# A change to a kernel

A Trainium2 kernel in Tile for eight cores. Each change is traced through the code before it is run; then its result is given, and at the end why.

## The inputs

From the reference program:

~~~python
D_MODEL = 1024
BATCH = 1
SEQ = 2048
DEPTH = 1
CHUNK = 64
POOL_WIDTH = D_MODEL // 2
POOL_GROUPS = 4
POOL_GROUP_DIM = POOL_WIDTH // POOL_GROUPS
POOL_WINDOWS = (2, 4, 8, 16)
CONV_WIDTH = D_MODEL // 2
CONV_K = 31
D_FF = 4 * D_MODEL
IN_COLS = POOL_WIDTH + 2 * CONV_WIDTH + 2 * D_MODEL
EPS = 1e-6
kernel_name = "hybrid_pool_conformer_conv_gated_block"
_drawn_inputs = setup_float32
def setup_float32(seed: int = 0) -> dict:
    key = jax.random.key(0)
    ks = jax.random.split(key, 20)
    L, D = DEPTH, D_MODEL
    nrm = lambda k, shape, fan_in: jax.random.normal(k, shape, jnp.float32) * (fan_in ** -0.5)
    gain = lambda k, shape: 1.0 + 0.05 * jax.random.normal(k, shape, jnp.float32)
    return {
        "x": jax.random.normal(ks[0], (BATCH, SEQ, D), jnp.float32),
        "norm_mix_pre": gain(ks[1], (L, D)),
        "w_in": nrm(ks[2], (L, D, IN_COLS), D),
        "pool_w": nrm(ks[3], (L, POOL_GROUPS, POOL_GROUP_DIM, POOL_GROUP_DIM), POOL_GROUP_DIM),
        "pool_scale": gain(ks[4], (L, POOL_WIDTH)),
        "w_pool_out": nrm(ks[5], (L, POOL_WIDTH, D), POOL_WIDTH),
        "conv_w": nrm(ks[6], (L, CONV_K, CONV_WIDTH), CONV_K),
        "conv_b": 0.02 * jax.random.normal(ks[7], (L, CONV_WIDTH), jnp.float32),
        "conv_ln_g": gain(ks[8], (L, CONV_WIDTH)),
        "conv_ln_b": 0.02 * jax.random.normal(ks[9], (L, CONV_WIDTH), jnp.float32),
        "w_conv_out": nrm(ks[10], (L, CONV_WIDTH, D), CONV_WIDTH),
        "w_o": nrm(ks[11], (L, D, D), D),
        "norm_mix_post": gain(ks[12], (L, D)),
        "norm_mlp_pre": gain(ks[13], (L, D)),
        "w_up": nrm(ks[14], (L, D, D_FF), D),
        "w_down": nrm(ks[15], (L, D_FF, D), D_FF),
        "norm_mlp_post": gain(ks[16], (L, D)),
    }
def setup_float32(seed=0):
    import zlib
    import numpy as np
    out = dict(_drawn_inputs(seed))
    spreads = {}
    factors = {'conv_b': 3.583, 'conv_ln_b': 6.818}
    for name, (base, spread) in spreads.items():
        noise = np.random.default_rng([zlib.crc32(name.encode()), seed]).standard_normal(out[name].shape)
        drawn = base * np.exp(spread * noise) if base else spread * noise
        out[name] = __import__('jax').numpy.asarray(drawn.astype(out[name].dtype))
    for name, factor in factors.items():
        out[name] = (out[name] * factor).astype(out[name].dtype)
    return out
def setup_inputs():
    return {k: jnp.asarray(v).astype(jnp.bfloat16) for k, v in setup_float32(0).items()}
~~~

## The kernel

This version passes the check below. Lines that stand in the diff are not repeated here, as marked.

~~~python
# ... lines 1 to 3 stand in the diff
BF = mybir.dt.bfloat16
F32 = mybir.dt.float32
ACT = mybir.ActivationFunctionType
ALU = mybir.AluOpType
D = 1024
S = 2048
R = 256
H = 32
# ... lines 12 to 26 stand in the diff
    out = outs[0]
    x = ins["x"]
    pid_s = nc.sync.partition_id()
# ... lines 30 to 46 stand in the diff
        def seq(name, shape, dt_):
            n = mybir.dt.size(dt_)
            for d_ in shape[1:]:
                n *= d_
            t = at(name, shape, dt_, eoff[0])
            eoff[0] += (n + 31) // 32 * 32
# ... lines 53 to 77 stand in the diff
            nc.sync.dma_start(out=t[:], in_=src)
            return t
# ... lines 80 to 175 stand in the diff
            wn = 2 << g
            tmp = sp.tile([128, 16], F32, name="ptmp")
            nc.gpsimd.tensor_tensor(tmp[:], cur[:, H:H + 16], cst[:, 1 + g * 16:17 + g * 16], ALU.mult)
# ... lines 179 to 313 stand in the diff
                inc = cc.remote_dma_broadcast_einops(every[:], res[:, rt, :], remote_sem=recv, repeat="R p f -> S p R f")
                cc.wait_inc(recv, inc, acquire=[every[:]])
            o = out[0, :, :].rearrange("(r t p) f -> t p r f", r=8, t=2)
            nc.sync.dma_start(out=o[rt], in_=every[:])
~~~

## The check

Each version is built for the chip and then run in the instruction-level simulator with its race detector on. The run must end, and the outputs must be finite and agree with the reference within bounds. A version can fail by a data race, a semaphore race, a deadlock, NaN or inf, wrong values, a read of memory that it has not written, or a refusal by the build. The simulator fills memory that was never written with NaN and refuses most reads of bytes that still belong to an earlier tile. Tile gives a tile its slot at its first write; tiles of one tag take their slots in the order in which the code first writes them, while other ready work may be reordered; a deadlock over slots is found when the kernel is built. The race detector takes semaphore waits and drains, with what follows from them, as order. Queue order serves between TensorE's matmuls and transposes, except in the row-tile case below; on another engine it does not order a compute instruction's write after an earlier compute instruction's read, whatever the distance. It also counts as data races, when nothing orders them, two engines on one PSUM bank and 32-partition quadrant, reads included; two matmuls from different row tiles of one tiling mode into one bank and quadrant; and two Pool instructions in which different Q7 cores both read or both write the same 16 partitions, the cores being counted from each operand's start partition. A wait on an engine's compute instruction covers its earlier compute instructions. Most reads of SBUF or PSUM bytes last written under another tensor's name are refused, padding included.

## Change 1, to the kernel above

~~~diff
--- before.py
+++ after.py
@@ -1,3 +1,4 @@
+import contextlib
 import numpy as np
 import concourse.bass as bass
 from concourse import mybir
@@ -12,15 +13,18 @@
 RH = R + H
 FF = 4096
 EPS = 1e-6
+KB = 1024
+VW = 284
 def input_shard_spec():
     return {}
 def _consts():
-    t = np.zeros((8, 128, 65), np.float32)
+    t = np.zeros((8, 128, 97), np.float32)
     for c in range(8):
         t[c, :, 0] = 0.0 if c == 0 else 1.0
         for g, w in enumerate((2, 4, 8, 16)):
             for i in range(16):
                 t[c, :, 1 + g * 16 + i] = 1.0 / min(c * R + i + 1, w)
+        t[c, :, 65:97] = np.tile(np.eye(32, dtype=np.float32), (4, 1))
     return t
 def kernel(tc, ins, outs):
     nc = tc.nc
@@ -30,17 +34,12 @@
     pid_a = nc.scalar.partition_id()
     cst_d = nc.inline_tensor(_consts(), name="cst_tab")
     idn_d = nc.inline_tensor(np.eye(128, dtype=np.float32), name="idn_tab")
-    import contextlib
     with contextlib.ExitStack() as ctx:
         cp = ctx.enter_context(tc.sbuf_pool(name="cp", bufs=1))
         sp = ctx.enter_context(tc.sbuf_pool(name="sp", bufs=2))
-        KB = 1024
         A0, B0, C0, D0, E0 = 0, 56 * KB, 72 * KB, 88 * KB, 136 * KB
         offs = {}
         def at(name, shape, dt_, off):
-            n = 1
-            for d_ in shape[1:]:
-                n *= d_
             offs[name] = off
             return cp.tile(shape, dt_, name=name, tag=name, offset=off)
         eoff = [E0]
@@ -53,25 +52,21 @@
             return t
         ps = ctx.enter_context(tc.psum_pool(name="ps", bufs=4))
         pn = ctx.enter_context(tc.psum_pool(name="pn", bufs=2))
+        def pst(name, dt_=F32):
+            return ps.tile([128, 512], dt_, name=name, tag="mm")
         xa = seq("xa", [128, 2, D], BF)
         xh = seq("xh", [H, D], BF)
+        cst = seq("cst", [128, 97], F32)
+        idf = seq("idf", [128, 128], F32)
+        idb = seq("idb", [128, 128], BF)
+        g1r = seq("g1r", [8, 128], BF)
+        nc.gpsimd.dma_start(out=idf[:], in_=idn_d[:, :])
         nc.sync.dma_start(out=xa[:, 0, :], in_=x[0, bass.ds(pid_s * R, 128), :])
-        nc.scalar.dma_start(out=xh[:], in_=x[0, bass.ds((pid_a * R + (S - H)) % S, H), :])
-        nc.sync.dma_start(out=xa[:, 1, :], in_=x[0, bass.ds(pid_s * R + 128, 128), :])
-        cst = seq("cst", [128, 65], F32)
+        nc.scalar.dma_start(out=xa[:, 1, :], in_=x[0, bass.ds(pid_a * R + 128, 128), :])
+        nc.gpsimd.dma_start(out=g1r[:], in_=ins["norm_mix_pre"][0, :].rearrange("(r p) -> r p", p=128))
+        nc.sync.dma_start(out=xh[:], in_=x[0, bass.ds((pid_s * R + (S - H)) % S, H), :])
         nc.scalar.dma_start(out=cst[:], in_=cst_d[bass.ds(pid_a, 1), :, :].rearrange("o p f -> (o p) f"))
-        idf = seq("idf", [128, 128], F32)
-        nc.gpsimd.dma_start(out=idf[:], in_=idn_d[:, :])
-        idb = seq("idb", [128, 128], BF)
-        nc.vector.tensor_copy(idb[:], idf[:])
-        vrow = seq("vrow", [32, 128], BF)
-        for nm, r0, n in (("norm_mix_pre", 0, 8), ("norm_mlp_pre", 8, 8), ("pool_scale", 16, 4),
-                          ("conv_b", 20, 4), ("conv_ln_g", 24, 4), ("conv_ln_b", 28, 4)):
-            nc.gpsimd.dma_start(out=vrow[r0:r0 + n, :], in_=ins[nm][0, :].rearrange("(r p) -> r p", p=128))
-        cwr = seq("cwr", [124, 128], BF)
-        nc.gpsimd.dma_start(out=cwr[:], in_=ins["conv_w"][0, :, :].rearrange("k (c p) -> (k c) p", p=128))
-        pw = seq("pw", [128, 4, 128], BF)
-        nc.gpsimd.dma_start(out=pw[:], in_=ins["pool_w"][0, :, :, :].rearrange("g c d -> c g d"))
+        nc.scalar.preload_act_table(ACT.Sigmoid)
         w_in = ins["w_in"][0, :, :].rearrange("(k p) n -> p k n", p=128)
         def wload(src, k, n, nm, off):
             t = at(nm, [128, k, n], BF, off)
@@ -80,96 +75,145 @@
         glu_w = []
         for c in range(2):
             t = at(f"wglu{c}", [128, 8, 2, 256], BF, A0 + 8 * KB * c)
-            for h in range(2):
+            for h in (1, 0):
                 nc.sync.dma_start(out=t[:, :, h, :], in_=w_in[:, :, 512 + h * 512 + c * 256: 512 + h * 512 + c * 256 + 256])
             glu_w.append(t)
+        cwr = seq("cwr", [128, 4, 32], BF)
+        nc.gpsimd.memset(cwr[:], 0.0)
+        cw = ins["conv_w"]
+        nc.gpsimd.dma_start(out=cwr[0:16, 1:4, :], in_=cw[0, 0:3, :].rearrange("j (G c) -> G j c", c=32))
+        for q in range(1, 8):
+            nc.gpsimd.dma_start(out=cwr[16 * q:16 * q + 16, :, :], in_=cw[0, 4 * q - 1:4 * q + 3, :].rearrange("j (G c) -> G j c", c=32))
+        vrow = seq("vrow", [24, 128], BF)
+        for nm, r0, n in (("pool_scale", 0, 4), ("conv_b", 4, 4), ("conv_ln_g", 8, 4), ("conv_ln_b", 12, 4), ("norm_mlp_pre", 16, 8)):
+            nc.scalar.dma_start(out=vrow[r0:r0 + n, :], in_=ins[nm][0, :].rearrange("(r p) -> r p", p=128))
         wpool = wload(w_in[:, :, 0:512], 8, 512, "wpool", A0 + 16 * KB)
-        wg = [wload(w_in[:, :, 1536 + 512 * i: 1536 + 512 * (i + 1)], 8, 512, f"wg{i}", A0 + (24 + 8 * i) * KB) for i in range(4)]
+        pw = seq("pw", [128, 4, 128], BF)
+        wg = [wload(w_in[:, :, 1536 + 512 * i: 1536 + 512 * (i + 1)], 8, 512, f"wg{i}", A0 + (24 + 8 * i) * KB) for i in range(2)]
+        nc.scalar.dma_start(out=pw[:], in_=ins["pool_w"][0, :, :, :].rearrange("g c d -> c g d"))
+        wg += [wload(w_in[:, :, 1536 + 512 * i: 1536 + 512 * (i + 1)], 8, 512, f"wg{i}", A0 + (24 + 8 * i) * KB) for i in range(2, 4)]
         wpo = wload(ins["w_pool_out"][0, :, :].rearrange("(k p) n -> p k n", p=128), 4, 1024, "wpo", B0)
         wco = wload(ins["w_conv_out"][0, :, :].rearrange("(k p) n -> p k n", p=128), 4, 1024, "wco", B0 + 8 * KB)
         w_o = ins["w_o"][0, :, :].rearrange("(k p) n -> p k n", p=128)
         wo = [wload(w_o[:, 4 * i:4 * i + 4, :], 4, 1024, f"wo{i}", C0 + 8 * KB * i) for i in range(2)]
         w_up = ins["w_up"][0, :, :].rearrange("(k p) n -> p k n", p=128)
-        wup = [wload(w_up[:, :, 512 * i:512 * (i + 1)], 8, 512, f"wup{i}", D0 + 8 * KB * i if i < 6 else A0 + 8 * KB * (i - 6)) for i in range(2)]
+        def load_up(i):
+            off = D0 + 8 * KB * i if i < 6 else A0 + 8 * KB * (i - 6)
+            return wload(w_up[:, :, 512 * i:512 * (i + 1)], 8, 512, f"wup{i}", off)
+        wup = [load_up(i) for i in range(5)]
         gpost = seq("gpost", [128, D], BF)
         nc.gpsimd.dma_start(out=gpost[:], in_=ins["norm_mix_post"][0:1, :].to_broadcast([128, D]))
         gmlp = seq("gmlp", [128, D], BF)
         nc.gpsimd.dma_start(out=gmlp[:], in_=ins["norm_mlp_post"][0:1, :].to_broadcast([128, D]))
-        mhalf = seq("mhalf", [128, 2], F32)
-        nc.gpsimd.memset(mhalf[:], -0.5)
         ones = seq("ones", [128, 128], BF)
-        nc.gpsimd.memset(ones[:], 1.0)
-        vT = seq("vT", [128, 32], F32)
-        pt = ps.tile([128, 512], BF, name="pt", tag="mm")
-        nc.tensor.transpose(pt[:, :32], vrow[:], idb[:32, :32])
-        nc.vector.tensor_copy(vT[:], pt[:, :32])
-        cwT = seq("cwT", [128, 124], F32)
-        pt2 = ps.tile([128, 512], BF, name="pt2", tag="mm")
-        nc.tensor.transpose(pt2[:, :124], cwr[:], idb[:124, :124])
-        nc.vector.tensor_copy(cwT[:], pt2[:, :124])
-        def rstd_of(ss, n, nm, np_=128, w=1):
-            ms = sp.tile([128, 2], F32, name=nm + "_ms", tag="ms")
-            nc.vector.tensor_scalar(ms[:np_, :w], ss, 1.0 / n, EPS, ALU.mult, ALU.add)
-            rs = sp.tile([128, 2], F32, name=nm + "_rs", tag="rs")
-            nc.gpsimd.tensor_tensor(rs[:np_, :w], ms[:np_, :w], mhalf[:np_, :w], ALU.pow)
+        nc.vector.memset(ones[:], 1.0)
+        mhalf = seq("mhalf", [128, 256], F32)
+        nc.vector.memset(mhalf[:], -0.5)
+        onf = seq("onf", [128, 128], F32)
+        nc.vector.memset(onf[:], 1.0)
+        warm = at("warm", [128, 512], BF, D0 + 40 * KB)
+        nc.vector.memset(warm[:], 0.0)
+        nc.vector.tensor_copy(idb[:], idf[:])
+        pw0 = pst("pwarm")
+        for i in range(14):
+            nc.tensor.matmul(pw0[:], lhsT=ones[:], rhs=warm[:], start=True, stop=True)
+        def pow_half(dst, src, w):
+            nc.gpsimd.tensor_tensor(dst, src, mhalf[:src.shape[0], :w], ALU.pow)
+        def small(nm):
+            return sp.tile([128, 1], F32, name=nm, tag=nm)
+        hT = seq("hT", [128, 8, RH], BF)
+        dgs = [seq(f"dg{i}", [128, 128], BF) for i in range(3)]
+        g1T = seq("g1T", [128, 8], F32)
+        ptg = pst("ptg", BF)
+        nc.tensor.transpose(ptg[:, :8], g1r[:], idb[:8, :8])
+        ss = [small(f"ss{i}") for i in range(4)]
+        junk = sp.tile([128, D], BF, name="junk", tag="junk", bufs=1)
+        nc.scalar.activation(junk[:], xa[:, 1, :], ACT.Square, accum_out=ss[1][:])
+        junk = sp.tile([128, D], BF, name="junk", tag="junk", bufs=1)
+        nc.vector.tensor_tensor_reduce(junk[:], xa[:, 0, :], xa[:, 0, :], 1.0, 0.0, ALU.mult, ALU.add, ss[0][:])
+        junk = sp.tile([128, D], BF, name="junk", tag="junk", bufs=1)
+        nc.scalar.activation(junk[:H, :512], xh[:, 512:], ACT.Square, accum_out=ss[3][:H, :])
+        def diag_of(i, n):
+            ms = small(f"ms{i}")
+            nc.vector.tensor_scalar(ms[:n, :], ss[i][:n, :], 1.0 / D, EPS, ALU.mult, ALU.add)
+            rs = small(f"rs{i}")
+            pow_half(rs[:n, :], ms[:n, :], 1)
             return rs
-        hT = seq("hT", [128, 8, RH], BF)
-        parts = [(xh[:, :], H, 0), (xa[:, 0, :], 128, H), (xa[:, 1, :], 128, H + 128)]
-        diags = []
-        for i, (xt, n, c0) in enumerate(parts):
-            ss = sp.tile([128, 1], F32, name=f"ss{i}")
-            junk = sp.tile([128, D], BF, name=f"junk{i}", tag="junk", bufs=1)
-            if i == 1:
-                nc.vector.tensor_tensor_reduce(junk[:n, :], xt, xt, 1.0, 0.0, ALU.mult, ALU.add, ss[:n, :])
+        rs0 = diag_of(0, 128)
+        nc.vector.tensor_scalar(dgs[0][:], idb[:], rs0[:], None, ALU.mult)
+        rs1 = diag_of(1, 128)
+        nc.vector.tensor_scalar(dgs[1][:], idb[:], rs1[:], None, ALU.mult)
+        junk = sp.tile([128, D], BF, name="junk", tag="junk", bufs=1)
+        nc.vector.tensor_tensor_reduce(junk[:H, :512], xh[:, :512], xh[:, :512], 1.0, 0.0, ALU.mult, ALU.add, ss[2][:H, :])
+        nc.vector.tensor_tensor(ss[2][:H, :], ss[2][:H, :], ss[3][:H, :], ALU.add)
+        rs2_ = diag_of(2, H)
+        nc.vector.tensor_scalar(dgs[2][:H, :H], idb[:H, :H], rs2_[:H, :], cst[:H, 0:1], ALU.mult, ALU.mult)
+        nc.vector.tensor_copy(g1T[:], ptg[:, :8])
+        pTs = []
+        for k in range(8):
+            if k % 4 == 0:
+                pTa = pn.tile([128, D], F32, name="pTa", tag="nat")
+                pTs += [pTa[:, 0:512], pTa[:, 512:1024]]
+            elif k % 4 > 1:
+                pTs.append(pst("pT")[:])
+        for k in range(8):
+            for i in (0, 1):
+                nc.tensor.matmul(pTs[k][:, H + 128 * i:H + 128 * i + 128], lhsT=xa[:, i, k * 128:(k + 1) * 128], rhs=dgs[i][:], start=True, stop=True)
+        for k in range(8):
+            nc.tensor.matmul(pTs[k][:, 0:H], lhsT=xh[:, k * 128:(k + 1) * 128], rhs=dgs[2][:H, :H], start=True, stop=True)
+            if k % 2 == 0:
+                nc.vector.tensor_scalar(hT[:, k, :], pTs[k][:, :RH], g1T[:, k:k + 1], None, ALU.mult)
             else:
-                nc.scalar.activation(junk[:n, :], xt, ACT.Square, accum_out=ss[:n, :])
-            rs = rstd_of(ss[:n, :], D, f"n1_{i}", n)
-            dg = seq(f"dg{i}", [128, 128], BF)
-            if i == 0:
-                nc.vector.tensor_scalar(dg[:n, :n], idb[:n, :n], rs[:n, 0:1], cst[:n, 0:1], ALU.mult, ALU.mult)
-            else:
-                nc.vector.tensor_scalar(dg[:n, :n], idb[:n, :n], rs[:n, 0:1], None, ALU.mult)
-            diags.append(dg)
-        for k in range(8):
-            p = ps.tile([128, 512], F32, name="pT", tag="mm")
-            for i, (xt, n, c0) in enumerate(parts):
-                nc.tensor.matmul(p[:, c0:c0 + n], lhsT=xt[:, k * 128:(k + 1) * 128], rhs=diags[i][:n, :n], start=True, stop=True)
-            if k % 2 == 0:
-                nc.vector.tensor_scalar(hT[:, k, :], p[:, :RH], vT[:, k:k + 1], None, ALU.mult)
-            else:
-                nc.scalar.activation(hT[:, k, :], p[:, :RH], ACT.Copy, scale=vT[:, k:k + 1])
+                nc.scalar.activation(hT[:, k, :], pTs[k][:, :RH], ACT.Copy, scale=g1T[:, k:k + 1])
         def mm(p, w, rhs, nk):
             for k in range(nk):
                 nc.tensor.matmul(p, lhsT=w(k), rhs=rhs(k), start=(k == 0), stop=(k == nk - 1))
         v = seq("v", [128, 4, RH], BF)
+        vs = seq("vs", [128, 4, R], BF)
         for ct in range(4):
             w = glu_w[ct // 2]
             cs = slice((ct % 2) * 128, (ct % 2) * 128 + 128)
-            pg = ps.tile([128, 512], F32, name="pg", tag="mm")
+            pg = pst("pg")
             mm(pg[:, :RH], lambda k: w[:, k, 1, cs], lambda k: hT[:, k, :], 8)
-            sg = sp.tile([128, RH], BF, name="sg")
+            sg = sp.tile([128, RH], BF, name="sg", tag="bh", bufs=4)
             nc.scalar.activation(sg[:], pg[:, :RH], ACT.Sigmoid)
-            pa = ps.tile([128, 512], F32, name="pa", tag="mm")
+            pa = pst("pa")
             mm(pa[:, :RH], lambda k: w[:, k, 0, cs], lambda k: hT[:, k, :], 8)
             nc.vector.tensor_tensor(v[:, ct, :], pa[:, :RH], sg[:], ALU.mult)
-        dgs = [at(f"dgs{i}", [128, 31, 128], BF, D0 + (16 + 8 * i) * KB) for i in range(4)]
-        for ct in range(4):
-            for k in range(31):
-                j = k * 4 + ct
-                if k % 2:
-                    nc.gpsimd.tensor_scalar(dgs[ct][:, k, :], idb[:], cwT[:, j:j + 1], None, ALU.mult)
+        vT = seq("vT", [128, 24], F32)
+        pt = pst("pt", BF)
+        nc.tensor.transpose(pt[:, :24], vrow[:], idb[:24, :24])
+        nc.tensor.transpose(pt[:, 128:256], cwr[:].rearrange("p j c -> p (j c)"), idb[:])
+        nc.vector.tensor_copy(vT[:], pt[:, :24])
+        wq = seq("wq", [128, 128], BF)
+        nc.vector.tensor_copy(wq[:], pt[:, 128:256])
+        msk = seq("msk", [128, 32], BF)
+        nc.vector.tensor_copy(msk[:], cst[:, 65:97])
+        V = seq("V", [128, 4, 4, VW], BF)
+        sga = seq("sga", [128, 8, R], BF)
+        sgb = seq("sgb", [128, 8, R], BF)
+        wst = at("wst", [128, 128, 32], BF, D0 + 40 * KB)
+        for h in range(4):
+            hs = slice(32 * h, 32 * h + 32)
+            nc.gpsimd.tensor_tensor(wst[:, hs, :], msk[:, None, :].to_broadcast([128, 32, 32]),
+                                    wq[:, hs, None].to_broadcast([128, 32, 32]), ALU.mult)
+        for g in range(4):
+            for j in range(4):
+                o_, i_ = V[32 * j:32 * j + 32, g, :, :], v[32 * g:32 * g + 32, :, 1 + j:1 + j + VW]
+                if j == 3:
+                    nc.scalar.copy(o_, i_)
                 else:
-                    nc.vector.tensor_scalar(dgs[ct][:, k, :], idb[:], cwT[:, j:j + 1], None, ALU.mult)
+                    nc.vector.tensor_copy(o_, i_)
         pooled = seq("pooled", [128, 4, R], BF)
         for g in range(4):
-            pu = ps.tile([128, 512], F32, name="pu", tag="mm")
+            pu = pst("pu")
             mm(pu[:, :RH], lambda k: wpool[:, k, g * 128:(g + 1) * 128], lambda k: hT[:, k, :], 8)
-            u = sp.tile([128, RH], F32, name="u")
+            u = sp.tile([128, RH], F32, name="u", tag="f1k", bufs=6)
             nc.scalar.copy(u[:], pu[:, :RH])
             cur, lo = u, 0
             for j in range(g + 1):
                 sh = 1 << j
-                nxt = sp.tile([128, RH], F32, name=f"ws{j}", tag="ws")
+                nxt = sp.tile([128, RH], F32, name=f"ws{j}", tag="f1k", bufs=6)
                 lo += sh
                 nc.gpsimd.tensor_tensor(nxt[:, lo:], cur[:, lo:], cur[:, lo - sh:RH - sh], ALU.add)
                 cur = nxt
@@ -179,135 +223,178 @@
             nc.gpsimd.tensor_tensor(pooled[:, g, 0:16], tmp[:], u[:, H:H + 16], ALU.subtract)
             nc.vector.scalar_tensor_tensor(pooled[:, g, 16:], cur[:, H + 16:], 1.0 / wn, u[:, H + 16:], ALU.mult, ALU.subtract)
         mixed = seq("mixed", [128, 4, R], BF)
-        vc = seq("vc", [128, 4, R], F32)
         vcb = seq("vcb", [128, 4, R], BF)
         vsq = seq("vsq", [128, 4, R], BF)
-        sga = seq("sga", [128, 8, R], BF)
-        sgb = seq("sgb", [128, 8, R], BF)
         def gates(dst, half, ts):
             for t in ts:
-                pgt = ps.tile([128, 512], F32, name="pgt", tag="mm")
+                pgt = pst("pgt")
                 w = wg[half * 2 + t // 4]
                 mm(pgt[:, :R], lambda k: w[:, k, (t % 4) * 128:(t % 4) * 128 + 128], lambda k: hT[:, k, H:], 8)
                 nc.scalar.activation(dst[:, t, :], pgt[:, :R], ACT.Sigmoid)
         gates(sga, 0, range(8))
         for ct in range(4):
-            pc = ps.tile([128, 512], F32, name="pc", tag="mm")
-            for k in range(31):
-                nc.tensor.matmul(pc[:, :R], lhsT=dgs[ct][:, k, :], rhs=v[:, ct, 2 + k:2 + k + R], start=(k == 0), stop=(k == 30))
-            nc.vector.tensor_scalar(vc[:, ct, :], pc[:, :R], vT[:, 20 + ct:21 + ct], None, ALU.add)
-            nc.vector.tensor_copy(vcb[:, ct, :], vc[:, ct, :])
-            nc.scalar.activation(vsq[:, ct, :], vc[:, ct, :], ACT.Square)
+            pc = pst("pc")
+            for q in range(8):
+                for g in range(4):
+                    nc.tensor.matmul(pc[32 * g:32 * g + 32, :R], lhsT=wst[:, q * 16 + ct * 4 + g, :], rhs=V[:, g, ct, 4 * q:4 * q + R],
+                                     start=(q == 0), stop=(q == 7), tile_position=(0, 32 * g))
+            nc.scalar.activation(vsq[:, ct, :], pc[:, :R], ACT.Square, bias=vT[:, 4 + ct:5 + ct])
+            nc.vector.tensor_scalar(vcb[:, ct, :], pc[:, :R], vT[:, 4 + ct:5 + ct], None, ALU.add)
         for g in range(4):
-            pm = ps.tile([128, 512], F32, name="pm", tag="mm")
+            pm = pst("pm")
             nc.tensor.matmul(pm[:, :R], lhsT=pw[:, g, :], rhs=pooled[:, g, :], start=True, stop=True)
-            nc.scalar.activation(mixed[:, g, :], pm[:, :R], ACT.Copy, scale=vT[:, 16 + g:17 + g])
-        mA = seq("mA", [128, 8, R], BF)
-        for t in range(8):
-            pA = ps.tile([128, 512], F32, name="pA", tag="mm")
-            mm(pA[:, :R], lambda k: wpo[:, k, t * 128:(t + 1) * 128], lambda k: mixed[:, k, :], 4)
-            nc.vector.tensor_tensor(mA[:, t, :], pA[:, :R], sga[:, t, :], ALU.mult)
-        wup += [wload(w_up[:, :, 512 * i:512 * (i + 1)], 8, 512, f"wup{i}", D0 + 8 * KB * i if i < 6 else A0 + 8 * KB * (i - 6)) for i in range(2, 8)]
-        st = ps.tile([128, 512], F32, name="st", tag="mm")
-        for rt in range(2):
-            rs_ = slice(rt * 128, rt * 128 + 128)
-            for ct in range(4):
-                nc.tensor.matmul(st[:, rt:rt + 1], lhsT=vcb[:, ct, rs_], rhs=ones[:, 0:1], start=(ct == 0), stop=(ct == 3))
-            for ct in range(4):
-                nc.tensor.matmul(st[:, 2 + rt:3 + rt], lhsT=vsq[:, ct, rs_], rhs=ones[:, 0:1], start=(ct == 0), stop=(ct == 3))
+            nc.scalar.activation(mixed[:, g, :], pm[:, :R], ACT.Copy, scale=vT[:, g:g + 1])
+        st = pst("st")
+        for ct in range(4):
+            nc.tensor.matmul(st[:, 0:R], lhsT=ones[:], rhs=vcb[:, ct, :], start=(ct == 0), stop=(ct == 3))
+        for ct in range(4):
+            nc.tensor.matmul(st[:, R:2 * R], lhsT=ones[:], rhs=vsq[:, ct, :], start=(ct == 0), stop=(ct == 3))
+        mu = seq("mu", [128, R], F32)
+        lrs = seq("lrs", [128, R], F32)
+        var = sp.tile([128, R], F32, name="var", tag="f1k", bufs=6)
+        nc.scalar.activation(var[:], st[:, 0:R], ACT.Square, scale=1.0 / 512)
+        nc.vector.tensor_scalar(mu[:], st[:, 0:R], 1.0 / 512, None, ALU.mult)
+        nc.vector.scalar_tensor_tensor(var[:], st[:, R:2 * R], 1.0 / 512, var[:], ALU.mult, ALU.subtract)
+        nc.vector.tensor_scalar(var[:], var[:], 0.0, EPS, ALU.max, ALU.add)
+        pow_half(lrs[:], var[:], R)
         gates(sgb, 1, range(8))
-        mu = seq("mu", [128, 2], F32)
-        nc.vector.tensor_scalar(mu[:], st[:, 0:2], 1.0 / 512, None, ALU.mult)
-        mu2 = seq("mu2", [128, 2], F32)
-        nc.vector.tensor_tensor(mu2[:], mu[:], mu[:], ALU.mult)
-        var = seq("var", [128, 2], F32)
-        nc.vector.scalar_tensor_tensor(var[:], st[:, 2:4], 1.0 / 512, mu2[:], ALU.mult, ALU.subtract)
-        nc.vector.tensor_scalar(var[:], var[:], 0.0, EPS, ALU.max, ALU.add)
-        lrs = seq("lrs", [128, 2], F32)
-        nc.gpsimd.tensor_tensor(lrs[:], var[:], mhalf[:], ALU.pow)
-        lmr = seq("lmr", [128, 2], F32)
-        nc.vector.tensor_tensor(lmr[:], mu[:], lrs[:], ALU.mult)
-        onf = seq("onf", [128, 128], F32)
-        nc.gpsimd.memset(onf[:], 1.0)
-        pb = ps.tile([128, 512], F32, name="pb", tag="mm")
-        bc = seq("bc", [128, 512], F32)
-        for q, src in ((0, lrs), (1, lmr)):
-            for rt in range(2):
-                df = sp.tile([128, 128], F32, name="df")
-                nc.vector.tensor_scalar(df[:], idf[:], src[:, rt:rt + 1], None, ALU.mult)
-                nc.tensor.matmul(pb[:, q * 256 + rt * 128: q * 256 + rt * 128 + 128], lhsT=onf[:], rhs=df[:], start=True, stop=True)
-        nc.vector.tensor_copy(bc[:], pb[:])
-        vs = seq("vs", [128, 4, R], BF)
-        for ct in range(4):
-            t1 = sp.tile([128, R], F32, name="ln1", tag="ln")
-            t2 = t3 = t1
-            nc.vector.tensor_tensor(t1[:], vc[:, ct, :], bc[:, 0:256], ALU.mult)
-            nc.vector.tensor_tensor(t2[:], t1[:], bc[:, 256:512], ALU.subtract)
-            nc.vector.tensor_scalar(t3[:], t2[:], vT[:, 24 + ct:25 + ct], vT[:, 28 + ct:29 + ct], ALU.mult, ALU.add)
-            t4 = sp.tile([128, R], BF, name="ln4")
-            nc.scalar.activation(t4[:], t3[:], ACT.Sigmoid)
-            nc.vector.tensor_tensor(vs[:, ct, :], t3[:], t4[:], ALU.mult)
+        cen = []
+        for ct in range(4):
+            t1 = sp.tile([128, R], F32, name="cen", tag="f1k", bufs=6)
+            nc.vector.tensor_tensor(t1[:], vcb[:, ct, :], mu[:], ALU.subtract)
+            cen.append(t1)
+        for ct in range(4):
+            yl = sp.tile([128, R], BF, name="yl", tag="bh", bufs=4)
+            nc.vector.tensor_tensor(yl[:], cen[ct][:], lrs[:], ALU.mult)
+            t4 = sp.tile([128, R], BF, name="ln4", tag="bh", bufs=4)
+            nc.scalar.activation(t4[:], yl[:], ACT.Sigmoid, scale=vT[:, 8 + ct:9 + ct], bias=vT[:, 12 + ct:13 + ct])
+            nc.vector.tensor_scalar(yl[:], yl[:], vT[:, 8 + ct:9 + ct], vT[:, 12 + ct:13 + ct], ALU.mult, ALU.add)
+            nc.vector.tensor_tensor(vs[:, ct, :], yl[:], t4[:], ALU.mult)
+        wup += [load_up(i) for i in range(5, 8)]
         mg = seq("mg", [128, 8, R], BF)
         for t in range(8):
-            pB = ps.tile([128, 512], F32, name="pB", tag="mm")
+            pA = pst("pA")
+            mm(pA[:, :R], lambda k: wpo[:, k, t * 128:(t + 1) * 128], lambda k: mixed[:, k, :], 4)
+            nc.vector.tensor_tensor(mg[:, t, :], pA[:, :R], sga[:, t, :], ALU.mult)
+        for t in range(8):
+            pB = pst("pB")
             mm(pB[:, :R], lambda k: wco[:, k, t * 128:(t + 1) * 128], lambda k: vs[:, k, :], 4)
-            t5 = sp.tile([128, R], BF, name="mb")
+            t5 = sp.tile([128, R], BF, name="mb", tag="bh", bufs=4)
             nc.vector.tensor_tensor(t5[:], pB[:, :R], sgb[:, t, :], ALU.mult)
-            nc.vector.tensor_tensor(mg[:, t, :], t5[:], mA[:, t, :], ALU.add)
-        x1 = at("x1", [128, 2, D], F32, offs["vc"])
+            nc.vector.tensor_tensor(mg[:, t, :], t5[:], mg[:, t, :], ALU.add)
+        w_dn = ins["w_down"][0, :, :].rearrange("(k p) n -> p k n", p=128)
+        wdn = [wload(w_dn[:, 4 * i:4 * i + 4, :], 4, 1024, f"wdn{i}", [A0 + 16 * KB, A0 + 24 * KB, A0 + 32 * KB, A0 + 40 * KB, A0 + 48 * KB, B0, B0 + 8 * KB][i]) for i in range(7)]
+        x1 = at("x1", [128, 2, D], F32, offs["pooled"])
+        x1b = at("x1b", [128, 2, D], BF, offs["v"])
         h2T = at("h2T", [128, 8, R], BF, offs["hT"])
-        for rt in range(2):
+        bc2 = seq("bc2", [128, R], F32)
+        ups = at("ups", [128, 32, R], BF, offs["V"])
+        rs_o = [None, None]
+        def mean_sq(sa, sb, nm):
+            ms = small(nm)
+            nc.vector.tensor_scalar(sa[:], sa[:], 1.0 / D, EPS, ALU.mult, ALU.add)
+            nc.vector.tensor_scalar(ms[:], sb[:], 1.0 / D, sa[:], ALU.mult, ALU.add)
+            rs = sp.tile([128, 1], F32, name=nm + "r", tag=nm + "r")
+            pow_half(rs[:], ms[:], 1)
+            return rs
+        def oproj(rt):
             po = pn.tile([128, D], F32, name="po", tag="nat")
-            for h in range(2):
+            sq = [small("ssa"), small("ssb")]
+            for h in range(2):
+                hs = slice(h * 512, h * 512 + 512)
                 for k in range(8):
-                    nc.tensor.matmul(po[:, h * 512:(h + 1) * 512], lhsT=mg[:, k, rt * 128:(rt + 1) * 128],
-                                     rhs=wo[k // 4][:, k % 4, h * 512:(h + 1) * 512], start=(k == 0), stop=(k == 7))
-            ss = sp.tile([128, 1], F32, name="sso")
-            junk = sp.tile([128, D], BF, name="junko", tag="junk", bufs=1)
-            nc.scalar.activation(junk[:], po[:], ACT.Square, accum_out=ss[:])
-            rs = rstd_of(ss[:], D, "n2")
-            nc.vector.scalar_tensor_tensor(x1[:, rt, :], po[:], rs[:, 0:1], gpost[:], ALU.mult, ALU.mult)
-            nc.gpsimd.tensor_tensor(x1[:, rt, :], x1[:, rt, :], xa[:, rt, :], ALU.add)
-            ss2 = sp.tile([128, 1], F32, name="ss2")
-            junk = sp.tile([128, D], BF, name="junkp", tag="junk", bufs=1)
-            nc.scalar.activation(junk[:], x1[:, rt, :], ACT.Square, accum_out=ss2[:])
-            rs2 = rstd_of(ss2[:], D, "n3")
-            h2 = sp.tile([128, D], BF, name="h2")
-            nc.vector.tensor_scalar(h2[:], x1[:, rt, :], rs2[:, 0:1], None, ALU.mult)
-            for k2 in range(2):
+                    nc.tensor.matmul(po[:, hs], lhsT=mg[:, k, rt * 128:(rt + 1) * 128], rhs=wo[k // 4][:, k % 4, hs], start=(k == 0), stop=(k == 7))
+                jk = sp.tile([128, D], BF, name="junk", tag="junk", bufs=1)
+                nc.scalar.activation(jk[:, :512], po[:, hs], ACT.Square, accum_out=sq[h][:])
+                nc.vector.tensor_tensor(x1[:, rt, hs], po[:, hs], gpost[:, hs], ALU.mult)
+            rs_o[rt] = mean_sq(sq[0], sq[1], f"mso{rt}")
+            for h in range(2):
+                hs = slice(h * 512, h * 512 + 512)
+                nc.vector.scalar_tensor_tensor(x1b[:, rt, hs], x1[:, rt, hs], rs_o[rt][:], xa[:, rt, hs], ALU.mult, ALU.add)
+        def trans(rt):
+            for h in range(2):
                 p = ps.tile([128, 4, 128], BF, name="p2T", tag="mm")
                 for k in range(4):
-                    nc.tensor.transpose(p[:, k, :], h2[:, (k2 * 4 + k) * 128:(k2 * 4 + k + 1) * 128], idb[:])
-                for k in range(4):
-                    kk = k2 * 4 + k
-                    if k % 2:
-                        nc.scalar.activation(h2T[:, kk, rt * 128:(rt + 1) * 128], p[:, k, :], ACT.Copy, scale=vT[:, 8 + kk:9 + kk])
-                    else:
-                        nc.vector.tensor_scalar(h2T[:, kk, rt * 128:(rt + 1) * 128], p[:, k, :], vT[:, 8 + kk:9 + kk], None, ALU.mult)
-        w_dn = ins["w_down"][0, :, :].rearrange("(k p) n -> p k n", p=128)
-        wdn = [wload(w_dn[:, 4 * i:4 * i + 4, :], 4, 1024, f"wdn{i}", [A0 + 16 * KB, A0 + 24 * KB, A0 + 32 * KB, A0 + 40 * KB, A0 + 48 * KB, B0, B0 + 8 * KB, C0][i]) for i in range(8)]
-        ups = [at(f"up{i}", [128, 16, R], BF, offs["sga"] + 8 * KB * i) for i in range(2)]
-        for f in range(32):
-            pf = ps.tile([128, 512], F32, name="pf", tag="mm")
+                    nc.tensor.transpose(p[:, k, :], x1b[:, rt, (h * 4 + k) * 128:(h * 4 + k + 1) * 128], idb[:])
+                if h == 0:
+                    nc.vector.tensor_tensor(h2T[:, 0:4, rt * 128:(rt + 1) * 128], p[:], vT[:, 16:20, None].to_broadcast([128, 4, 128]), ALU.mult)
+                else:
+                    for k in range(4, 8):
+                        nc.scalar.activation(h2T[:, k, rt * 128:(rt + 1) * 128], p[:, k - 4, :], ACT.Copy, scale=vT[:, 16 + k:17 + k])
+        def norm2(rt):
+            jk = sp.tile([128, D], BF, name="junk", tag="junk", bufs=1)
+            s2 = small("s2")
+            nc.scalar.activation(jk[:], x1b[:, rt, :], ACT.Square, accum_out=s2[:])
+            m2 = small("m2")
+            nc.vector.tensor_scalar(m2[:], s2[:], 1.0 / D, EPS, ALU.mult, ALU.add)
+            r2 = small("r2")
+            pow_half(r2[:], m2[:], 1)
+            df = sp.tile([128, 128], F32, name="df")
+            nc.vector.tensor_scalar(df[:], idf[:], r2[:], None, ALU.mult)
+            return df
+        def bcast2(rt, df):
+            pb = pst("pb")
+            nc.tensor.matmul(pb[:, :128], lhsT=onf[:], rhs=df[:], start=True, stop=True)
+            nc.vector.tensor_copy(bc2[:, rt * 128:(rt + 1) * 128], pb[:, :128])
+        def up_mm(p, f, rs_):
             w = wup[f // 4]
-            mm(pf[:, :R], lambda k: w[:, k, (f % 4) * 128:(f % 4) * 128 + 128], lambda k: h2T[:, k, :], 8)
-            rl = sp.tile([128, R], F32, name="rl", tag="ln")
-            nc.scalar.activation(rl[:], pf[:, :R], ACT.Relu)
-            nc.vector.tensor_tensor(ups[f // 16][:, f % 16, :], rl[:], rl[:], ALU.mult)
-        res = at("res", [128, 2, D], BF, offs["pooled"])
+            mm(p, lambda k: w[:, k, (f % 4) * 128:(f % 4) * 128 + 128], lambda k: h2T[:, k, rs_], 8)
+        def up_half(rt):
+            pu8 = pn.tile([128, D], F32, name="pu8", tag="nat")
+            return pu8
+        def up_half_mm(rt, pu8, fs):
+            for f in fs:
+                up_mm(pu8[:, f * 128:(f + 1) * 128], f, slice(rt * 128, rt * 128 + 128))
+        def up_half_evac(rt, pu8):
+            for h in range(2):
+                t = at(f"rl8{rt}{h}", [128, 4, 128], F32, offs["mg"] + 2 * KB * h)
+                nc.vector.scalar_tensor_tensor(t[:], pu8[:, h * 512:(h + 1) * 512].rearrange("p (f r) -> p f r", f=4), 0.0,
+                                               bc2[:, None, rt * 128:(rt + 1) * 128].to_broadcast([128, 4, 128]), ALU.max, ALU.mult)
+                nc.scalar.activation(ups[:, h * 4:h * 4 + 4, rt * 128:(rt + 1) * 128], t[:], ACT.Square)
+        oproj(0)
+        oproj(1)
+        trans(0)
+        df0 = norm2(0)
+        u0 = up_half(0)
+        up_half_mm(0, u0, range(0, 6))
+        bcast2(0, df0)
+        up_half_mm(0, u0, range(6, 8))
+        trans(1)
+        up_half_evac(0, u0)
+        df1 = norm2(1)
+        u1 = up_half(1)
+        up_half_mm(1, u1, range(0, 6))
+        bcast2(1, df1)
+        up_half_mm(1, u1, range(6, 8))
+        up_half_evac(1, u1)
+        wdn.append(wload(w_dn[:, 28:32, :], 4, 1024, "wdn7", C0))
+        for f in range(8, 32):
+            pf = pst("pf")
+            up_mm(pf[:, :R], f, slice(0, R))
+            rl = sp.tile([128, R], F32, name="rl", tag="f1k", bufs=6)
+            nc.vector.scalar_tensor_tensor(rl[:], pf[:, :R], 0.0, bc2[:], ALU.max, ALU.mult)
+            nc.scalar.activation(ups[:, f, :], rl[:], ACT.Square)
+            if f in (12, 16):
+                rt = (f - 12) // 4
+                nc.vector.scalar_tensor_tensor(x1[:, rt, :], x1[:, rt, :], rs_o[rt][:], xa[:, rt, :], ALU.mult, ALU.add)
+        assert eoff[0] <= 208 * KB - 15 * KB, eoff[0] / KB
+        res = at("res", [128, 2, D], BF, offs["mg"])
         everys = [at(f"every{i}", [128, 8, D], BF, D0 + 16 * KB * i) for i in range(2)]
         for rt in range(2):
             pd = pn.tile([128, D], F32, name="pd", tag="nat")
-            for k in range(32):
-                for h in range(2):
-                    nc.tensor.matmul(pd[:, h * 512:(h + 1) * 512], lhsT=ups[k // 16][:, k % 16, rt * 128:(rt + 1) * 128],
-                                     rhs=wdn[k // 4][:, k % 4, h * 512:(h + 1) * 512], start=(k == 0), stop=(k == 31))
-            ss = sp.tile([128, 1], F32, name="ssd")
-            junk = sp.tile([128, D], BF, name="junkd", tag="junk", bufs=1)
-            nc.scalar.activation(junk[:], pd[:], ACT.Square, accum_out=ss[:])
-            rs = rstd_of(ss[:], D, "n4")
-            nc.vector.scalar_tensor_tensor(pd[:], pd[:], rs[:, 0:1], gmlp[:], ALU.mult, ALU.mult)
-            nc.vector.tensor_tensor(res[:, rt, :], pd[:], x1[:, rt, :], ALU.add)
+            sq = [small("ssa"), small("ssb")]
+            fg = at(f"fg{rt}", [128, D], F32, offs["hT"])
+            for h in range(2):
+                hs = slice(h * 512, h * 512 + 512)
+                for k in range(32):
+                    nc.tensor.matmul(pd[:, hs], lhsT=ups[:, k, rt * 128:(rt + 1) * 128], rhs=wdn[k // 4][:, k % 4, hs], start=(k == 0), stop=(k == 31))
+                jk = sp.tile([128, D], BF, name="junk", tag="junk", bufs=1)
+                nc.scalar.activation(jk[:, :512], pd[:, hs], ACT.Square, accum_out=sq[h][:])
+                nc.vector.tensor_tensor(fg[:, hs], pd[:, hs], gmlp[:, hs], ALU.mult)
+            rs = mean_sq(sq[0], sq[1], f"msd{rt}")
+            for h in range(2):
+                hs = slice(h * 512, h * 512 + 512)
+                nc.vector.scalar_tensor_tensor(res[:, rt, hs], fg[:, hs], rs[:], x1[:, rt, hs], ALU.mult, ALU.add)
             every = everys[rt]
             with tc.collective(replica_groups=[list(range(8))], shared_outs=[every[:]], sems=1) as cc:
                 (recv,) = cc.sems
~~~

### Trace

1. Hunks in order.
- Header: `KB` and `VW = 284` become globals, and the table widens to 97 columns with a tiled 32x32 identity.
- Setup: `pst` makes one-bank "mm" tiles, loads move between queues, and `g1r`, `cwr` [128,4,32] and `vrow` [24,128] change shape.
- Weights: five of eight `wup` load early. `warm` and `wst` share D0+40 KiB.
- Norm 1: eight `pTs` are open at once, in two "nat" tiles and four "mm" tiles.
- Conv: eight K=128 matmuls per 32-channel group over `V` and `wst`, at `tile_position=(0, 32 * g)`.
- Layer norm: statistics are broadcast by an all-ones matmul.
- Tail: `x1`, `x1b`, `h2T`, `ups`, `rl8..`, `fg` and `res` reuse older offsets. The MLP norm scale is applied after the up projection, through `bc2`.

2. Does the space fit? The `seq` bytes are added in order.
- xa 4096, xh 2048, cst 416, idf 512, idb/g1r/cwr/vrow 1024: 8096.
- pw 1024, gpost and gmlp 4096, ones 256, mhalf 1024, onf 512: 15008.
- hT 4608, dg 768, g1T 32, v 2304, vs 2048, vT 96, wq 256, msk 64: 25184.
- V 9088, sga and sgb 8192, pooled/mixed/vcb/vsq 8192, mu and lrs 2048, mg 4096, bc2 1024: 57824.

The assert allows 193-136 = 57 KiB = 58368, so 544 bytes remain. The `sp` pool holds ptmp 128, bh 4x576 = 2304, f1k 6x1152 = 6912, junk 2048, df 1024 and 23 small tags x 2 x 32 = 1472, which is 13888 against 15360. PSUM takes 4 + 2x2 = 8 banks. All of it fits.

3. Do the aliased regions cover only dead data?
- `x1`, 8192 bytes at `pooled`, spans pooled, mixed, vcb and vsq exactly. Their last readers (`pm`, `pA`, `cen`, `st`) stand before `oproj`.
- `x1b`, 4096 bytes, lies in v+vs = 4352. The last `vs` read is in `pB`, which feeds `mg`, which feeds `oproj`.
- `ups`, 16384 bytes, lies in V+sga+sgb = 17280, all read before `mg` is complete.
- `rl8` and `res` lie in `mg`, last read by `oproj(1)`, which is traced before `up_half_evac(0)`.
- `fg`, 4096 bytes, lies in hT's 4608. `h2T` is last read at f=31.

Each new name is written before its reads. For example `h2T[:, 0:8, 0:128]` is fully written by `trans(0)` before `up_half_mm(0, ...)` reads that slice.

4. Do the weight regions collide? `wup4` ends at D0+40 KiB. `warm` and then the 8 KiB `wst` use 40..48, and `load_up(5)` follows the conv in code. `wup6` and `wup7` take the GLU weights' place. `wdn0..4` replace wpool and wg, `wdn5` and `wdn6` replace wpo and wco after `pB`, and `wdn7` replaces `wo0` after both `oproj` calls. Each later load waits only for readers earlier in the code, so the in-order sync queue forms no cycle.

5. Is the conv arithmetic right? `cwr[16q+G, j, c]` is tap 4q-1+j of channel 32G+c. For q=0 the rows start at j=1, and j=0 keeps the memset's zero. After the transpose, `wq[32j+c, 16q+G]` holds that tap, and `wst[p, m, c']` keeps it only where c'=c. `V[32j+c, g, ct, t]` = `v[32g+c, ct, 1+j+t]`. The sum at t is over w[4q-1+j]·v[1+j+4q+t]; with k=4q-1+j that is v[2+k+t], the deleted loop's index. First trip q=0, j=1: k=0, v[2+t]. Middle q=3, j=2: k=13, v[15+t]. Last q=7, j=3: k=30, v[32+t]. The bounds are 1+3+284 = 288 = RH and 28+256 = 284 = VW. The index G=4ct+g gives channel 128ct+32g+c. It agrees.

6. Do the four interleaved conv groups destroy one another's bits? Each has `start=(q == 0)` on its own 32 partitions of one bank. The Trainium skill's PSUM page says the clear covers the bank only on the quadrants written, and that groups in different quadrants are independent. All four use row tile 0, and different column tiles may share a bank. The output starts at 32g, matching the tile position; lhsT is [128,32]. Accumulation survives.

7. The partition-shifted copies `V[32 * j:...]` from `v[32 * g:...]` have one input each, with starts on quadrant boundaries, on DVE or ACT. The DVE two-input quadrant hazard needs two SBUF tensor inputs, so it does not arise.

8. Can the eight open `pTs` deadlock? The mm order is pwarm, ptg, then pT for k=2,3,6,7. The last two need pwarm and ptg freed. pwarm has only matmul accessors, and ptg is freed by `tensor_copy(g1T[:], ptg[:, :8])`, which depends on no later matmul. The nat tiles take two fresh slots. The second loop evacuates all eight, DVE on even k and ACT on odd k, in separate banks.

9. Other tags. f1k has six slots: g=3 uses u plus four ws, with each ws freed by the next; later var plus four cen makes five. bh has four slots and two live per layer-norm trip. junk has one slot, with write-only users. The nat order is po0, po1, u0, u1, pd0, pd1; u0 waits for po0's ACT and DVE reads, which do not depend on u0. f=8..31 cycles mm normally. No tag blocks itself.

10. Are there bank conflicts? `po[:, hs]`, `pc` and `st` are read by both ACT and DVE. Tile orders two engines on one bank of a tensor. Two live tiles never share a bank.

11. Pool operands are all SBUF and all start at partition 0 (`mhalf[:32]`, wst, pooled), so each Q7 core stays on its own partitions. `pow_half` has `mhalf` 256 wide, enough for w=R, and it is memset before use.

12. Layer norm: `ones` sums 512 channels into every partition. var = E[x²] - mu², clamped, plus EPS, to the power -0.5; bias and gain columns 4, 8 and 12 match the `vrow` order. The second `start` in `st` clears bits only, after the first group has finished, and its data stays.

13. Tail values: `mean_sq` forms (sa+sb)/D+EPS. `x1b` = po·gpost·rs+xa. relu(p)·r2 equals relu(p·r2) because r2 is positive, and `bc2` is onf times diag(r2), in row order. `bcast2` precedes each evacuation. `x1` is finished at f=12 and 16, before `res` reads it, from the still-held `rs_o`. The gain columns 16..23 match norm_mlp_pre.

14. Legality: PSUM writes from DVE no longer occur, and each DVE instruction has at most one PSUM tensor input. Transposes keep bf16 in and out. `preload_act_table` and the inferring of a tile size are builder behaviour not printed here.

15. Weighing: no step found a fault. The riskiest new access is the conv's four quadrant groups in one bank reading `V` and `wst`, closed by `pc[32 * g:32 * g + 32, :R]` with `start=(q == 0)` per quadrant. The thin space margin is the other risk, and the byte sum closes it. The forecast is that the version should pass, with a small remainder for a builder refusal.

Verdict before the run: it passes the check (chance of passing: 80 in 100).

### Result

The version passed the check.

## Why change 1 passed

A near version deadlocked:

~~~text
concourse.bass_interp.DeadlockException: Deadlock detected!
Tile warm_185 (needed by I-186, InstMemset from kernel.py::115) is waiting for a slot of tag 'warm' (without tag= or offset=, a tile's tag is its name) of pool 'cp' (bufs=1); live tiles on the bytes of that tag's free slots: wpo_157.
Tile every0_1532 (needed by I-1616, InstRemoteDMABroadcastHostgenTriggerAnt from kernel.py::399) is waiting for a slot of tag 'every0' (without tag= or offset=, a tile's tag is its name) of pool 'cp' (bufs=1); live tiles on the bytes of that tag's free slots: wup0_165, wup1_167.
[cut]
~~~

From that version to this one:

~~~diff
--- before.py
+++ after.py
@@ -112,5 +112,5 @@
         onf = seq("onf", [128, 128], F32)
         nc.vector.memset(onf[:], 1.0)
-        warm = at("warm", [128, 512], BF, B0)
+        warm = at("warm", [128, 512], BF, D0 + 40 * KB)
         nc.vector.memset(warm[:], 0.0)
         nc.vector.tensor_copy(idb[:], idf[:])
@@ -170,4 +170,5 @@
                 nc.tensor.matmul(p, lhsT=w(k), rhs=rhs(k), start=(k == 0), stop=(k == nk - 1))
         v = seq("v", [128, 4, RH], BF)
+        vs = seq("vs", [128, 4, R], BF)
         for ct in range(4):
             w = glu_w[ct // 2]
@@ -189,5 +190,4 @@
         msk = seq("msk", [128, 32], BF)
         nc.vector.tensor_copy(msk[:], cst[:, 65:97])
-        vs = seq("vs", [128, 4, R], BF)
         V = seq("V", [128, 4, 4, VW], BF)
         sga = seq("sga", [128, 8, R], BF)
~~~

The easiest break is an `at(...)` offset whose bytes still hold an earlier live tile. `wpo` is written at `B0` before `warm` is first written, and its only readers are the later `pA` matmuls. With `warm` at `B0`, the message says `warm_185` waits for `wpo_157`. `pA` cannot run: its tile has tag "mm", tiles of one tag are first written in code order (the check's rule), and `pwarm`, the first "mm" tile, is written by the matmuls that read `warm`. `every0` waiting for `wup0` and `wup1` is likely only a consequence.

`warm = at("warm", [128, 512], BF, D0 + 40 * KB)` avoids this. `wup4` ends at D0+40 KiB, `wst` comes after `warm`, and `load_up(5)` comes after the conv in code.

The `vs` move protects another alias. `x1b` takes 4096 bytes from `offs["v"]`. Now v 2304 + vs 2048 = 4352 hold it, and both are dead by then. Before, `vT` followed `v` directly, so `x1b` would have covered it. `x1b` would wait for `vT`, whose late readers in `trans` need `x1b`. That cycle is likely; the printed message, which is cut, does not name the pair, and it was not run alone.

The trace in hindsight. Steps 3 and 4 decided it. Step 3 fits `x1b` into "v+vs = 4352" (2304 + 2048, adjacent), and step 4 gives `warm` bytes past `wup4`'s end. Neither says what another placement would block: `wpo` at `B0`, or `vT` under `x1b`. Step 15 named the conv groups as riskiest, while the near run broke on slots.

Step 2's sums recount: 57824 of 58368, and 13888 of 15360.

Step 1 has one slip that does not bear on the result: it lists `g1r` among the tiles that change shape, but the diff adds `g1r` as a new tile. Step 14 left `preload_act_table` and the tile-size inference to unseen builder behaviour; the pass settles that the build accepts them, and settles nothing about the chip.

To carry over. When a change places tiles at hand-chosen offsets, list for each first write the tiles already live on those bytes, and check that their last readers do not wait on the new tile, directly or through the first-write order of a shared tag. Recheck neighbours whenever a buffer is inserted or moved in a sequential layout that a later alias spans.
